# A change to a kernel

A Trainium2 kernel in Tile for eight cores. Each change is traced through the code before it is run; then its result is given, and at the end why.

## The inputs

From the reference program:

~~~python
D_MODEL = 2048
BATCH = 1
SEQ = 256
DEPTH = 2
GRID_W = 64
CTX_LEN = 256
N_MIXERS = 2
MIXER_MLA = 0
MIXER_FOURIER = 1
N_MLA_LAYERS = (DEPTH + 1) // 2
N_FNO_LAYERS = DEPTH // 2
N_HEADS = 16
Q_LORA = 512
KV_LORA = 512
QK_NOPE = 128
QK_ROPE = 64
V_DIM = 128
ROPE_BASE = 10000.0
Q_BLOCK = 128
SM_SCALE = (QK_NOPE + QK_ROPE) ** -0.5
FNO_GROUPS = 8
FNO_GROUP_DIM = D_MODEL // FNO_GROUPS
D_FF = 5632
CONV_W = 3
NORM_EPS = 1e-6
N_MOD = 6
kernel_name = "hybrid_mla_fnet_convffn_dit"
_drawn_inputs = setup_float32
def setup_float32(seed: int = 0) -> dict:
    key = jax.random.key(0)
    ks = jax.random.split(key, 20)
    nrm = jax.random.normal
    f32 = jnp.float32
    D = D_MODEL
    return {
        "x": nrm(ks[0], (BATCH, SEQ, D), f32),
        "c": nrm(ks[1], (BATCH, D), f32),
        "ctx": nrm(ks[2], (BATCH, CTX_LEN, D), f32),
        "c_ctx": nrm(ks[3], (D,), f32),
        "ada_w": nrm(ks[4], (DEPTH, D, N_MOD * D), f32) * D ** -0.5,
        "ada_b": nrm(ks[5], (DEPTH, N_MOD * D), f32) * 0.02,
        "norm1_g": 1.0 + 0.02 * nrm(ks[6], (DEPTH, D), f32),
        "norm2_g": 1.0 + 0.02 * nrm(ks[7], (DEPTH, D), f32),
        "mla_w_dqkv": nrm(ks[8], (N_MLA_LAYERS, D, Q_LORA + KV_LORA + QK_ROPE), f32) * D ** -0.5,
        "mla_q_norm_g": 1.0 + 0.02 * nrm(ks[9], (N_MLA_LAYERS, Q_LORA), f32),
        "mla_kv_norm_g": 1.0 + 0.02 * nrm(ks[10], (N_MLA_LAYERS, KV_LORA), f32),
        "mla_w_uq": nrm(ks[11], (N_MLA_LAYERS, Q_LORA, N_HEADS * (QK_NOPE + QK_ROPE)), f32) * Q_LORA ** -0.5,
        "mla_w_ukv": nrm(ks[12], (N_MLA_LAYERS, KV_LORA, N_HEADS * (QK_NOPE + V_DIM)), f32) * KV_LORA ** -0.5,
        "mla_w_o": nrm(ks[13], (N_MLA_LAYERS, N_HEADS * V_DIM, D), f32) * (N_HEADS * V_DIM) ** -0.5,
        "fno_w": nrm(ks[14], (N_FNO_LAYERS, D, D), f32) * D ** -0.5,
        "ffn_w_up": nrm(ks[15], (DEPTH, D, 2 * D_FF), f32) * D ** -0.5,
        "ffn_conv_w": nrm(ks[16], (DEPTH, CONV_W, 2 * D_FF), f32) * CONV_W ** -0.5,
        "ffn_conv_b": nrm(ks[17], (DEPTH, 2 * D_FF), f32) * 0.02,
        "ffn_w_down": nrm(ks[18], (DEPTH, D_FF, D), f32) * D_FF ** -0.5,
        "final_norm_g": 1.0 + 0.02 * nrm(ks[19], (D,), f32),
    }
def setup_float32(seed=0):
    import zlib
    import numpy as np
    out = dict(_drawn_inputs(seed))
    spreads = {}
    factors = {'norm1_g': 6.941,
     'norm2_g': 2.841,
     'mla_q_norm_g': 8.0,
     'mla_kv_norm_g': 8.0,
     'ffn_conv_b': 3.589,
     'final_norm_g': 2.922}
    for name, (base, spread) in spreads.items():
        noise = np.random.default_rng([zlib.crc32(name.encode()), seed]).standard_normal(out[name].shape)
        drawn = base * np.exp(spread * noise) if base else spread * noise
        out[name] = __import__('jax').numpy.asarray(drawn.astype(out[name].dtype))
    for name, factor in factors.items():
        out[name] = (out[name] * factor).astype(out[name].dtype)
    return out
def setup_inputs():
    return {k: jnp.asarray(v).astype(jnp.bfloat16) for k, v in setup_float32(0).items()}
~~~

## The kernel

This version passes the check below. Parts that the changes do not touch are left out, as marked.

~~~python
import numpy as np
import ml_dtypes
import contextlib
import concourse.bass as bass
import concourse.tile as tile
from concourse import mybir
BF = mybir.dt.bfloat16
F32 = mybir.dt.float32
F16 = mybir.dt.float16
ALU = mybir.AluOpType
ACTF = mybir.ActivationFunctionType
AX = mybir.AxisListType
DEP = mybir.DependencyInfo(mybir.DependencyClass.Sync, mybir.DependencyReason.DATA)
G8 = [list(range(8))]
A8 = ("core_a", "core_b", "hbm")
D = 2048
EPS = 1e-6
DFF = 5632
FF = DFF // 8
SM = 192 ** -0.5
CAP = 1100000
def input_shard_spec():
# ... lines 23 to 35 left out
def _tables():
# ... lines 37 to 58 left out
    C, S = np.cos(th) / 16.0, np.sin(th) / 16.0
# ... lines 60 to 64 left out
class _K:
    def __init__(self, tc, ins, outs):
        self.tc, self.nc, self.ins, self.outs = tc, tc.nc, ins, outs
        self.loads = []
        self.q = []
        self.pending = None
        self.ncoll = 0
    def load(self, out, in_):
        self.q.append((out, in_))
    def mark(self, name):
        self.q.append(name)
    def gate(self, ins, name):
        self.pending = ins
        self.pump(name)
    def pump(self, name):
        while True:
            e = self.q.pop(0)
            if isinstance(e, str):
                assert e == name, (e, name)
                return
            i = self.issue(*e)
            if self.pending is not None:
                self.tc.add_manual_dep(i.ins, self.pending.ins.name, DEP, reason="gate")
                self.pending = None
    def issue(self, out, in_):
# ... lines 90 to 94 left out
        for prev, m in reversed(self.loads):
            tot += m
            if tot > CAP:
                self.tc.add_manual_dep(i.ins, prev.ins.name, DEP, reason="window")
# ... lines 99 to 101 left out
    def coll(self, outs, sems):
        self.ncoll += 1
        return self.tc.collective(replica_groups=G8, shared_outs=outs, sems=sems)
    def run(self):
# ... lines 106 to 111 left out
        with contextlib.ExitStack() as st:
            P = lambda name, bufs=1: st.enter_context(tc.sbuf_pool(name=name, bufs=bufs))
# ... lines 114 to 118 left out
            ET = mybir.EngineType
            with tc.manual_schedule(engines={ET.PE, ET.Activation, ET.DVE, ET.Pool, ET.SP}):
                self.body(early_d, trig_d, late_d)
    def mm(self, shape=(128, 512), dt=F32):
        return self.psp.tile(list(shape), dt, name="mm", tag="mm")
    def sm(self, shape, dt=F32):
        return self.psm.tile(list(shape), dt, name="smt", tag="smt", bufs=2)
    def warm(self, n):
        ps = self.sm([128, 256])
        for _ in range(int(2 * n)):
            self.nc.tensor.matmul(ps[:], self.fill[:, 0:128], self.fill[:], start=True, stop=True)
    def body(self, early_d, trig_d, late_d):
        tc, nc, ins = self.tc, self.nc, self.ins
        cp, wp, tp = self.cp, self.wp, self.tp
        V, A, T, PL = nc.vector, nc.scalar, nc.tensor, nc.gpsimd
        T_ = lambda shape, dt, name, tag=None: cp.tile(list(shape), dt, name=name, tag=tag or name)
# ... lines 135 to 142 left out
        rc_ = T_([32, 128], BF, "rows_c")
        PL.dma_start(out=rc_[0:16, :], in_=ins["c"].rearrange("o (k p) -> (o k) p", p=128))
        PL.dma_start(out=rc_[16:32, :], in_=ins["c_ctx"].rearrange("(k p) -> k p", p=128))
        A.dma_start(out=early[:], in_=early_d[:, :])
        rows = T_([28, 128], BF, "rows")
        rowsB = T_([14, 128], BF, "rowsB")
        PL.dma_start(out=rows[0:4, :], in_=ins["norm1_g"].rearrange("l (t p) -> (l t) p", p=128))
        gpid = PL.partition_id()
        adab = ins["ada_b"].rearrange("l (m f) -> (l m) f", f=2048)
        for t in range(2):
            PL.dma_start(out=rows[4 + 12 * t : 16 + 12 * t, :],
                         in_=adab[:, t * 128 : t * 128 + 1920][:, bass.ds(gpid * 256, 128)])
        self.fill = early
# ... lines 156 to 158 left out
        pls = [wp.tile([128, 8, 192 + 64 * i], F16, name=f"pl{i}", tag=f"dnw{i}", bufs=1) for i in range(2)]
        rc1 = [wp.tile([128, 8, 192 + 64 * i], F16, name=f"rc1{i}", tag="dnw2" if i else "late", bufs=1) for i in range(2)]
        G = {}
        ada = {}
        def load_ada(l, m, halves=None, brk=None):
            if halves:
                hs_ = [wp.tile([128, 8, 256], BF, name="adah", tag=t, bufs=1) for t in halves]
                sl = lambda k: (hs_[k // 8], k % 8)
            else:
                w = wp.tile([128, 16, 256], BF, name="adaw", tag="adaw", bufs=3)
                sl = lambda k: (w, k)
            src = ins["ada_w"][l, :, m * 2048 : (m + 1) * 2048][:, bass.ds(pid * 256, 256)]
            src = src.rearrange("(k p) n -> p k n", p=128)
            for q in range(4):
                t, o = sl(q * 4)
                if q in (brk or {}):
                    self.mark(brk[q])
                if (l, m, q) == (0, 4, 1):
                    self.load(t[:, o : o + 2, :], src[:, 4:6, :])
                    self.mark('c')
                    self.load(t[:, o + 2 : o + 4, :], src[:, 6:8, :])
                else:
                    self.load(t[:, o : o + 4, :], src[:, q * 4 : q * 4 + 4, :])
            ada[l, m] = lambda k, c: sl(k)[0][:, sl(k)[1], c * 128 : (c + 1) * 128]
        load_ada(0, 1)
        wdq = wp.tile([128, 2, 1152], BF, name="wdq", tag="wdq", bufs=1)
        dsrc = ins["mla_w_dqkv"].rearrange("o (t p) n -> p (o t) n", p=128)
        for t in range(2):
            self.load(wdq[:, t, 0:1088], dsrc[:, t, :])
        load_ada(0, 0)
        wuq = wp.tile([128, 4, 512], BF, name="wuq")
        usrc = ins["mla_w_uq"].rearrange("o (t p) n -> p (o t) n", p=128)
        self.load(wuq[:, :, 0:384], usrc)
        wukv = wp.tile([128, 4, 512], BF, name="wukv", tag="wukv", bufs=1)
        ksrc = ins["mla_w_ukv"].rearrange("o (t p) n -> p (o t) n", p=128)
        for q0, n in ((0, 2), (2, 1), (3, 1)):
            self.load(wukv[:, q0 : q0 + n, :], ksrc[:, q0 : q0 + n, :])
            if q0 == 2:
                self.mark('a')
                self.pump('a')
        trig_o = T_([128, 2, 32], F16, "trig_o")
        trig_c = T_([128, 2, 68], F16, "trig_c")
        nc.sync.dma_start(out=trig_c[:], in_=trig_d[:, 512:648].rearrange("p (c n) -> p c n", c=2))
        for i in range(2):
            nc.sync.dma_start(out=trig_o[:, i, :], in_=trig_d[:, i * 256 : (i + 1) * 256][:, bass.ds(pid * 32, 32)])
        def load_col(w, src):
            for q in range(4):
                self.load(w[:, q * 4 : q * 4 + 4, :], src[:, q * 4 : q * 4 + 4, :])
        load_ada(0, 2)
        wo = wp.tile([128, 16, 256], BF, name="wo", tag="wo", bufs=1)
        wsrc = ins["mla_w_o"].rearrange("o (t p) n -> p (o t) n", p=128)
        load_ada(0, 4)
        for q in range(4):
            self.load(wo[:, q * 4 : q * 4 + 4, :], wsrc[:, q * 4 : q * 4 + 4, :])
        up, dn = {}, {}
        dnt = wp.tile([128, 2048], BF, name="dnt")
        def load_up(l, g, marks={}):
            c0, n, vo = ((0, 256, 256), (256, 448, 512))[g]
            w = wp.tile([128, 16, vo + n], BF, name=f"up{g}", tag=f"up{g}", bufs=1)
            wv = w[:].rearrange("p (r t) n -> p t r n", t=2)
            m = (4, 2)[g]
            i = 0
            for t in range(2):
                for r0, h in [(r0, h) for r0 in range(0, 8, m) for h in range(2)] if g or not t else [(r0, h) for h in range(2) for r0 in (0, 4)]:
                        if i in marks:
                            self.mark(marks[i])
                        i += 1
                        src = ins["ffn_w_up"][l][:, h * DFF : (h + 1) * DFF][:, bass.ds(pid * FF + c0, n)]
                        src = src.rearrange("(r t p) n -> p t r n", t=2, p=128)[:, t, r0 : r0 + m, :]
                        if (l, g, i) == (0, 0, 8):
                            self.load(wv[:, t, r0 : r0 + 2, h * vo : h * vo + n], src[:, 0:2])
                            self.mark('e')
                            self.load(wv[:, t, r0 + 2 : r0 + 4, h * vo : h * vo + n], src[:, 2:4])
                        else:
                            self.load(wv[:, t, r0 : r0 + m, h * vo : h * vo + n], src)
            up[l, g] = w
        def load_dn(l):
            src = ins["ffn_w_down"][l]
            ws = []
            for jj in range(3):
                w = wp.tile([128, 2 if jj < 2 else 1, 2048], BF, name="dnw", tag=f"dnw{jj}", bufs=1)
                for q in range(2 if jj < 2 else 1):
                    j = jj * 2 + q
                    for c in range(2):
                        cs_ = slice(c * 1024, (c + 1) * 1024)
                        self.load(w[:, q, cs_], src[j * 128 : (j + 1) * 128, cs_])
                    ws.append(w[:, q, :])
            self.load(dnt[0:64, :], src[640:704, :])
            ws.append(dnt[:])
            dn[l] = ws
        ones = T_([128, 128], BF, "ones")
        V.memset(ones[:], 1.0)
        mhalf = T_([128, 4], F32, "mhalf")
        V.memset(mhalf[:], -0.5)
        ones32 = T_([128, 128], F32, "ones32")
        PL.memset(ones32[:], 1.0)
        sst = T_([128, 4], F32, "sst")
        xsq = T_([128, 4, 256], BF, "xsq", "pT0")
        ssp = T_([128, 8], BF, "ssp")
        ssx = T_([128, 8, 8], BF, "ssx")
        for i in (2, 3, 0, 1):
            A.activation(xsq[:, i, :], xtok[:, i // 2, i % 2, :], ACTF.Square, accum_out=sst[:, i : i + 1])
        cps = self.sm([128, 32], BF)
        T.transpose(cps[:], rc_[:, :], ident[0:32, 0:32])
        cs = T_([128, 16, 2], F16, "cs")
        A.activation(cs[:].rearrange("p k v -> p v k"), cps[:].rearrange("p (v k) -> p v k", v=2), ACTF.Silu)
        A.activation(dum[:, 1:2], dum[:, 2:3], ACTF.Sqrt)
        act = T_([128, 6, 256], BF, "act")
        V.tensor_copy(ssp[:, 0:4], sst[:])
        V.tensor_tensor(ssp[:, 4:8], sst[:], ssp[:, 0:4], ALU.subtract)
        with self.coll([ssx[:]], 1) as cc:
            inc = cc.remote_dma_broadcast_einops(ssx[:], ssp[:], remote_sem=cc.sems[0], repeat="R p f -> S p R f")
            PL.dma_start(out=rowsB[4:8, :], in_=ins["mla_q_norm_g"].rearrange("l (t p) -> (l t) p", p=128))
            PL.dma_start(out=rowsB[8:12, :], in_=ins["mla_kv_norm_g"].rearrange("l (t p) -> (l t) p", p=128))
            PL.dma_start(out=rowsB[0:4, :], in_=ins["norm2_g"].rearrange("l (t p) -> (l t) p", p=128))
            PL.dma_start(out=rowsB[12:14, :], in_=ins["final_norm_g"].rearrange("(t p) -> t p", p=128))
            sel = T_([128, 2, 32], BF, "sel")
            PL.dma_start(out=sel[:], in_=self.sel_d[:, bass.ds(gpid * 64, 64)].rearrange("p (s i) -> p s i", s=2))
            cc.wait_inc(cc.sems[0], inc, acquire=[ssx[:]])
        vec = T_([128, 28], F32, "vec")
        vecB = T_([128, 14], F32, "vecB")
        n1g = lambda l: vec[:, 2 * l : 2 + 2 * l]
        n2g = lambda l: vecB[:, 2 * l : 2 + 2 * l]
        adabv = vec[:, 4:28].rearrange("p (t l m) -> p l m t", t=2, l=2)
        gg = T_([128, 4, 3], F32, "gg")
        v_kv = lambda ap: ap.rearrange("p (g r i) -> p r g i", g=2, r=8)
        v_x = lambda ap: ap.rearrange("p (r i) -> p r i", r=8)
        mods = {}
        gps = {}
        def gemv_mm(l, m, both=False):
            w = ada[l, m]
            n = 2 if both else 1
            ps = self.sm([128, 2, 2])
            for t in range(2):
                for k in range(16):
                    T.matmul(ps[:, t, 0:n], w(k, t), cs[:, k, 0:n],
                             start=k == 0, stop=k == 15)
            gps[l, m] = ps
        def gemv_part(l, m, ks):
            w = ada[l, m]
            if ks[0] == 0:
                gps[l, m] = self.sm([128, 2, 2])
            for t in range(2):
                for k in ks:
                    T.matmul(gps[l, m][:, t, 0:1], w(k, t), cs[:, k, 0:1],
                             start=k == 0 and t == 0, stop=k == 15 and t == 1)
        def gemv_add(l, m, both=False, out=None):
            ps = gps[l, m]
            o = out if out is not None else T_([128, 2, 2], F32, f"mod{l}{m}")
            b = adabv[:, l, m, :]
            if both:
                V.tensor_tensor(o[:], ps[:], b.unsqueeze(2).broadcast_to([128, 2, 2]), ALU.add)
            else:
                V.tensor_tensor(o[:, :, 0], ps[:, :, 0], b, ALU.add)
            mods[l, m] = o
            return o
        def gemv(l, m, both=False, out=None):
            gemv_mm(l, m, both)
            return gemv_add(l, m, both, out)
        def gvec(l, m, g, name, both=False, k=float(D) ** 0.5):
            o = mods[l, m]
            r = T_([128, 2, 2], F32, name)
            gs = T_([128, 2], F32, name + "s")
            V.tensor_scalar(gs[:], g, k, None, ALU.mult)
            for t in range(2):
                n = 2 if both else 1
                V.tensor_scalar(r[:, t, 0:n], o[:, t, 0:n], 1.0, gs[:, t : t + 1], ALU.add, ALU.mult)
            return r
        xps_ = []
        for g in (1, 0):
            xp = self.mm([128, 2, 256], BF)
            for s in range(2):
                for t in range(2):
                    T.transpose(xp[:, t, s * 128 : (s + 1) * 128], xtok[:, g, s, t * 128 : (t + 1) * 128], ident)
            xps_.append(xp)
        gps[0, 1] = self.sm([128, 2, 2])
        for q in range(4):
            for t in range(2):
# ... lines 337 to 341 left out
            if q == 2:
                vps = self.mm([128, 28], BF)
                T.transpose(vps[:], rows[:, :], ident[0:28, 0:28])
                V.tensor_copy(vec[:], vps[:])
# ... lines 346 to 353 left out
        with self.coll([r[:] for r in rc1] + [bpr[:]], 3) as cc:
            def wkv(t, c0):
                return wdq[:, t, c0 : c0 + 128]
            def dq(i, k):
                ev = A.copy if i else V.tensor_copy
                pl = pls[i]
                if k == 0:
                    ps = self.mm([128, 2, 256])
                    for j2 in range(2):
                        j = 2 * i + j2
# ... lines 364 to 368 left out
                else:
                    ps = self.mm()
                    c0 = 512 + (2 * i + k - 1) * 128
                    for t in range(2):
# ... lines 373 to 379 left out
            V.tensor_scalar(r1l[:], sstot[:], 1.0 / D, EPS, ALU.mult, ALU.add)
            PL.tensor_copy(wdq[:, :, 1088:1152], wdq[:, :, 1024:1088])
            PL.tensor_tensor(r1t[:], r1l[:], mhalf[:], ALU.pow)
            incs = []
            for k in range(4):
# ... lines 385 to 399 left out
            def send1(i):
                incs.append(cc.remote_dma_broadcast_einops(rc1[i][:], pls[i][:], remote_sem=cc.sems[i],
                                                           rearrange="R p S f -> S p R f"))
# ... lines 403 to 407 left out
            for v in range(2):
                V.tensor_tensor(shr[:, :, 1 - v], gps[0, 0][:, :, v], adabv[:, 0, 0, :], ALU.add)
            V.tensor_copy(xT[:], xps_[0][:])
            psB = self.sm([128, 14])
            for j in range(4):
                for t in range(2):
                    T.matmul(psB[:, 3 * j : 3 * j + 1], wdq[:, t, j * 128 : (j + 1) * 128], shr[:, t, 1:2],
                             start=t == 0, stop=t == 1)
            for j in range(5):
                c0 = 512 + j * 128
                o = 3 * j + 1 if j < 4 else 12
                for t in range(2):
                    T.matmul(psB[:, o : o + 2], wkv(t, c0), shr[:, t, :], start=t == 0, stop=t == 1)
            self.warm(1.5)
            bp = T_([128, 14], F16, "bp")
            last = V.tensor_copy(bp[:], psB[:])
            self.gate(last, 'c')
            incb = cc.remote_dma_broadcast_einops(bpr[:], bp[:], remote_sem=cc.sems[2], repeat="R p f -> S p R f")
            send1(1)
            inc0, inc = incs
            psRB = self.mm([128, 160])
            for s in range(2):
                T.matmul(psRB[:], ones32[:], dgr[:, s, 0:5, :], start=s == 0, stop=s == 1)
            rb1 = T_([128, 5, 32], F32, "rb1", "pT0")
            V.tensor_copy(rb1[:], psRB[:].rearrange("p (c i) -> p c i", i=32))
            psE = self.sm([96, 1])
            for s in range(2):
                T.matmul(psE[:], dgr[:, s, 5:8, :], ones32[:, 0:1], start=s == 0, stop=s == 1)
            epsr = T_([96, 1], F32, "epsr")
            V.tensor_copy(epsr[:], psE[:])
            qrz = {}
            for h in range(2):
                qrz[h] = T_([128, 256], F16, f"qrz{h}")
                PL.memset(qrz[h][:], 0.0)
            PL.memset(act[64:128, 5, :], 0.0)
            PL.tensor_copy(wuq[:, :, 384:512].rearrange("p j (h f) -> p j h f", h=2),
                           wuq[:, :, 0:384].rearrange("p j (h f) -> p j h f", h=2)[:, :, :, 128:192])
            cvr = T_([8, 1408], BF, "cvr", "S0")
            for (nm, r0, n) in (("ffn_conv_w", 0, 6), ("ffn_conv_b", 6, 2)):
                src = ins[nm]
                src = src.rearrange("l k (h f) -> (l k) h f", h=2) if n == 6 else src.rearrange("l (h f) -> l h f", h=2)
                PL.dma_start(out=cvr[r0 : r0 + n, 0:1280].rearrange("a (h f) -> a h f", h=2),
                             in_=src[:, :, bass.ds(gpid * FF, 640)])
                PL.dma_start(out=cvr[r0 : r0 + n, 1280:1408].rearrange("a (h f) -> a h f", h=2),
                             in_=src[:, :, bass.ds(gpid * FF + 640, 64)])
            cc.wait_inc(cc.sems[0], inc0, acquire=[rc1[0][:]])
            cc.wait_inc(cc.sems[2], incb, acquire=[bpr[:]])
            cc.wait_inc(cc.sems[1], inc, acquire=[rc1[1][:]])
        for i in range(2):
            PL.tensor_tensor(trig[:, i * 256 : (i + 1) * 256].rearrange("p (a b) -> p a b", a=4),
                             trig_c[:, i, 0:4].unsqueeze(2).broadcast_to([128, 4, 64]),
                             trig_c[:, i, 4:68].unsqueeze(1).broadcast_to([128, 4, 64]), ALU.mult)
        load_ada(0, 3)
        load_up(0, 0, {3: 'd'})
        load_up(0, 1)
        load_dn(0)
        load_ada(0, 5)
        load_ada(1, 1)
        load_ada(1, 0)
        late = wp.tile([128, 1536], BF, name="late", tag="late", bufs=1)
        self.load(late[:, 0:512], late_d[:, :])
        fno = wp.tile([128, 16, 256], BF, name="fno", tag="wo", bufs=1)
        load_col(fno, ins["fno_w"].rearrange("o (t p) n -> p (o t) n", p=128))
        load_ada(1, 2, halves=("wdq", "wukv"), brk={1: 'f'})
        load_ada(1, 4, halves=("wuq", "adax"), brk={1: 'g'})
        load_ada(1, 3, brk={1: 'h'})
        load_up(1, 0, {3: 'i'})
        load_up(1, 1)
        load_dn(1)
        load_ada(1, 5)
        self.mark('j')
        rcq = T_([128, 8, 128], F16, "rcq")
        rck = wp.tile([128, 8, 320], F16, name="rck", tag="up1", bufs=1)
        with self.coll([rcq[:], rck[:]], 2) as cc:
            vps = self.sm([128, 14], BF)
            T.transpose(vps[:], rowsB[:, :], ident[0:14, 0:14])
            V.tensor_copy(vecB[:], vps[:])
            for g in range(3):
                base = 4 if g == 0 else 8
                V.tensor_copy(gg[:, :, g], vecB[:, base : base + 4])
            csq = T_([128, 384], BF, "csq")
            cg = T_([128, 12, 32], F16, "cg", "x2")
            m2q = T_([128, 128], F16, "m2q")
            m2k = T_([128, 320], F16, "m2k")
            bs = T_([128, 14], F32, "bs")
            V.tensor_reduce(bs[:], bpr[:].rearrange("p r c -> p c r"), AX.X, ALU.add)
            brb = T_([128, 448], F16, "brb")
            V.tensor_tensor(brb[:, 0:384].rearrange("p (j g i) -> p j g i", j=4, g=3),
                            bs[:, 0:12].rearrange("p (j g) -> p j g", g=3).unsqueeze(3).broadcast_to([128, 4, 3, 32]),
                            rb1[:, 2:5, :].unsqueeze(1).broadcast_to([128, 4, 3, 32]), ALU.mult)
            V.tensor_tensor(brb[:, 384:448].rearrange("p (g i) -> p g i", g=2),
                            bs[:, 12:14].unsqueeze(2).broadcast_to([128, 2, 32]), rb1[:, 3:5, :], ALU.mult)
            psA = [self.mm([128, 192 + 64 * i]) for i in range(2)]
            def rowsum(i):
                for r in range(8):
                    T.matmul(psA[i][:], ident, rc1[i][:, r, :], start=r == 0, stop=False)
            def rowshift(i):
                T.matmul(psA[i][:], ident, brb[:, 192 * i : 448 if i else 192], start=False, stop=True)
                A.activation(csq[:, i * 192 : (i + 1) * 192], psA[i][:, 0:192], ACTF.Square)
            def colgain(i):
                V.tensor_tensor(cg[:, i * 6 : i * 6 + 6, :], psA[i][:, 0:192].rearrange("p (a i) -> p a i", i=32),
                                gg[:, i * 2 : i * 2 + 2, :].rearrange("p j g -> p (j g)").unsqueeze(2).broadcast_to([128, 6, 32]),
                                ALU.mult)
            rowsum(0)
            rowsum(1)
            rowshift(0)
            rowshift(1)
            colgain(0)
            psC = self.sm([96, 1])
            for j in range(4):
                T.matmul(psC[:], csq[:, j * 96 : (j + 1) * 96], ones[:, 0:1], start=j == 0, stop=j == 3)
            krx = T_([128, 32], F16, "krx")
            V.tensor_tensor(krx[:], psA[1][:, 224:256], rb1[:, 1, :], ALU.mult)
            r2l = T_([96, 1], F32, "r2l")
            r2 = T_([96, 1], F32, "r2")
            A.activation(r2l[:], psC[:], ACTF.Sqrt, bias=epsr[:], scale=1.0 / 512)
            A.activation(dum[:, 1:2], dum[:, 2:3], ACTF.Exp)
            psK = self.sm([128, 32])
            T.matmul(psK[:], rotT, krx[:], start=True, stop=True)
            colgain(1)
            V.reciprocal(r2[:], r2l[:])
            dg2 = T_([96, 96], F32, "dg2")
            V.tensor_scalar(dg2[:], ident[0:96, 0:96], r2[:], None, ALU.mult)
            psR = self.mm([128, 96])
            T.matmul(psR[:], ones32[0:96, :], dg2[:], start=True, stop=True)
            V.tensor_tensor(m2k[:, 256:288], psA[1][:, 192:224], rb1[:, 0, :], ALU.mult)
            t3 = T_([128, 2, 32], F32, "t3")
            V.tensor_tensor(t3[:, 0, :], krx[:], trig_o[:, 0, :], ALU.mult)
            V.tensor_tensor(t3[:, 1, :], psK[:], trig_o[:, 1, :], ALU.mult)
            V.tensor_tensor(m2k[:, 288:320], t3[:, 0, :], t3[:, 1, :], ALU.add)
            cgv = cg[:].rearrange("p (j g) i -> p j g i", g=3)
            V.tensor_tensor(m2q[:].rearrange("p (j i) -> p j i", j=4), cgv[:, :, 0, :],
                            psR[:, 0:32].unsqueeze(1).broadcast_to([128, 4, 32]), ALU.mult)
# ... lines 541 to 544 left out
            inck = cc.remote_dma_broadcast_einops(rck[:], m2k[:], remote_sem=cc.sems[1], repeat="R p f -> S p R f")
            PL.memset(dnt[64:128, :], 0.0)
            self.warm(6.5)
            gemv_mm(0, 2)
# ... lines 549 to 552 left out
            qn = {}
            qps = self.mm([128, 256])
            for j in range(4):
                T.matmul(qps[:], wuq[:, j, 384:512], cq(j), start=j == 0, stop=j == 3)
            qr = T_([128, 256], F16, "qr")
            A.activation(qr[:], qps[:], ACTF.Copy, scale=SM)
            def qproj(h):
                ps = self.mm([128, 256])
                for j in range(4):
                    T.matmul(ps[:], wuq[:, j, h * 192 : h * 192 + 128], cq(j), start=j == 0, stop=j == 3)
                qn[h] = T_([128, 256], F16, f"qn{h}")
                A.activation(qn[h][:], ps[:], ACTF.Copy, scale=SM)
            qproj(0)
            rot_ps = self.sm([128, 256])
            T.matmul(rot_ps[:], rotT, qr[:], start=True, stop=True)
            t1 = tp.tile([128, 256], F32, name="t1", tag="a0", bufs=3)
            t2 = tp.tile([128, 256], F32, name="t2", tag="a1", bufs=2)
# ... lines 570 to 578 left out
        def conv_mm():
            cvv = T_([128, 11, 8], F32, "cvv")
            cvp = self.sm([128, 11, 8], BF)
            for ct in range(11):
                o = 1280 if ct == 10 else (ct % 2) * 640 + (ct // 2) * 128
                T.transpose(cvp[:, ct, :], cvr[:, o : o + 128], ident[0:8, 0:8])
            cvp_.append((cvv, cvp))
        def conv_ev():
            cvv, cvp = cvp_[0]
            V.tensor_copy(cvv[:], cvp[:])
            self.cw = lambda l, k, ct: cvv[:, ct, l * 3 + k : l * 3 + k + 1]
            self.cb = lambda l, ct: cvv[:, ct, 6 + l : 7 + l]
            for l in range(2):
                csum[l] = T_([128, 11], F32, f"csum{l}")
                V.tensor_reduce(csum[l][:], cvv[:, :, l * 3 : l * 3 + 3], AX.X, ALU.add)
# ... lines 594 to 596 left out
        for j in range(4):
            PL.tensor_copy(ckvc[:, j, :, :], rck[:, :, j * 64 : j * 64 + 64])
        ckv = lambda j: rck[:, :, j * 64 : j * 64 + 64]
        kn = {}
        def kproj(h):
            ps = self.mm()
            for j in range(4):
                T.matmul(ps[:], wukv[:, j, h * 256 : h * 256 + 128], ckv(j), start=j == 0, stop=j == 3)
            kn[h] = T_([128, 512], F16, f"kn{h}")
            A.copy(kn[h][:], ps[:])
# ... lines 607 to 615 left out
        def scores(b):
            h, qt = b
            ps = self.mm()
            qs = slice(qt * 128, (qt + 1) * 128)
            T.matmul(ps[:], qn[h][:, qs], kn[h][:], start=True, stop=False)
            T.matmul(ps[:], qrz[h][:, qs], rope, start=False, stop=True)
            pss[b] = ps
        def soft1(b):
            nm = tp.tile([128, 1], F32, name="nm", bufs=4)
            V.tensor_reduce(nm[:], pss[b][:], AX.X, ALU.max, negate=True)
            p = tp.tile([128, 512], BF, name="p", bufs=4)
            su = tp.tile([128, 1], F32, name="su", bufs=4)
            A.activation(p[:], pss[b][:], ACTF.Exp, bias=nm[:], accum_out=su[:])
            ps_[b], nms[b] = p, su
        def soft2(b):
            ri = tp.tile([128, 1], F32, name="ri", bufs=4)
            V.reciprocal(ri[:], nms[b][:])
            dgs[b] = tp.tile([128, 128], BF, name="dg", bufs=4)
            PL.tensor_scalar(dgs[b][:], ident, ri[:], None, ALU.mult)
        def soft3(b):
            pt = self.mm([128, 4, 128])
            for kt in range(4):
                T.matmul(pt[:, kt, :], ps_[b][:, kt * 128 : (kt + 1) * 128], dgs[b][:], start=True, stop=True)
            pts[b] = pt
        def soft4(b):
            h, qt = b
            qs = slice(qt * 128, (qt + 1) * 128)
            (A.copy if qt else V.tensor_copy)(pTs[h][:, :, qs], pts[b][:])
        def vproj(kp):
            ps = self.mm([128, 2, 256])
            for k2 in range(2):
                kt = kp * 2 + k2
                for j in range(4):
                    T.matmul(ps[:, k2, :], ckvc[:, j, 2 * kt : 2 * kt + 2, :], vr(j),
                             start=j == 0, stop=j == 3)
            return ps
        def recv_bufs(l):
            return ([T_([128, 8, 258], BF, f"h2r{l}{t}", f"{'BA'[l]}{t}") for t in range(2)], T_([128, 8, 2], BF, f"ssr{l}"))
# ... lines 654 to 662 left out
        def pv(h):
            ops = self.mm([128, 256])
            for kt in range(4):
                T.matmul(ops[:], vt[:, kt, h * 128 : (h + 1) * 128], pTs[h][:, kt, :], start=kt == 0, stop=kt == 3)
            last = (A.copy if h else V.tensor_copy)(om[h][:], ops[:])
            if h:
                self.gate(last, 'e')
            return cc.remote_dma_broadcast_einops(oall[h][:], om[h][:], remote_sem=cc.sems[h],
                                                  repeat="R p f -> S p R f")
# ... lines 672 to 688 left out
        def colproj(w, src, pp, done, mid=None):
            for h in range(2):
                for t in range(2):
                    for r in range(8):
                        T.matmul(pp[t][:], w[:, 2 * r + h, t * 128 : (t + 1) * 128], src[h][:, r, :],
                                 start=h == 0 and r == 0, stop=h == 1 and r == 7)
                    if mid:
                        mid(h, t)
                    if h:
                        done(t)
        cw_ = lambda *a: self.cw(*a)
        cb_ = lambda *a: self.cb(*a)
        def ssq_tok(sq):
            ps = self.sm([128, 2])
            for s in range(2):
                for t in range(2):
                    T.matmul(ps[:, s : s + 1], sq[:, t, s * 128 : (s + 1) * 128], ones[:, 0:1],
                             start=t == 0, stop=t == 1)
            return ps
        def rstd_tok(view, name, root=False):
            tot = T_([128, 2], F32, name + "t")
            V.tensor_reduce(tot[:], view.rearrange("p r s -> p s r"), AX.X, ALU.add)
            r = T_([128, 2], F32, name)
            if root:
                V.reciprocal(r[:], tot[:])
                A.activation(r[:], r[:], ACTF.Sqrt)
                return r
            tote = T_([128, 2], F32, name + "e")
            V.tensor_scalar(tote[:], tot[:], D * EPS, None, ALU.add)
            PL.tensor_tensor(r[:], tote[:], mhalf[:, 0:2], ALU.pow)
            return r
        def ffn(l, proj, g1, res, x, Gm, gate, out, gap1, gap2, gap3, post, late_gate=None, tail=None, stack=None, cc=None):
            pay = [T_([128, 258], BF, f"h2p{l}{t}") for t in range(2)]
            for t in range(2):
                V.memset(pay[t][:, 257:258], 0.0)
            rcv, ssr_ = h2bufs[l]
            rG = T_([128, 2, 256], F32, f"rG{l}", "pT0")
            gG = T_([128, 2, 1], F32, f"gG{l}")
            V.tensor_tensor(gG[:], g1[:, :, 0:1], Gm[:, :, 0:1], ALU.mult)
            for t in range(2):
                V.tensor_scalar(rG[:, t, :], res(t), Gm[:, t, 0:1], None, ALU.mult)
            def shift():
                for t in range(2):
                    V.tensor_copy(pay[t][:, 256:257], mods[l, 3][:, t, 0:1])
            if l == 0:
                shift()
            ssy = T_([128, 2], BF, f"ssy{l}")
            sq = tp.tile([128, 2, 256], BF, name="sqx", tag="sqx")
            with contextlib.ExitStack() as own:
                own, sems = stack, (range(2, 5), range(5, 8))[l]
                pp = [self.mm([128, 256]) for _ in range(2)]
                incs = []
                def done(t):
                    V.scalar_tensor_tensor(pay[t][:, 0:256], pp[t][:], gG[:, t, :], rG[:, t, :], ALU.mult, ALU.add)
                    if l == 1 and t == 0:
                        gemv_part(1, 3, range(12, 16))
                        gemv_add(1, 3)
                        shift()
                    incs.append(cc.remote_dma_broadcast_einops(rcv[t][:], pay[t][:], remote_sem=cc.sems[sems[t]],
                                                               repeat="R p f -> S p R f"))
                    V.scalar_tensor_tensor(x[:, t, :], pp[t][:], g1[:, t, 0:1], res(t), ALU.mult, ALU.add)
                    A.activation(sq[:, t, :], x[:, t, :], ACTF.Square)
                proj(pp, done)
                inc = incs[0]
                self.warm(2)
                ps = ssq_tok(sq)
                self.gate(V.tensor_copy(ssy[:], ps[:]), 'fj'[l])
                inc2 = cc.remote_dma_broadcast_einops(ssr_[:], ssy[:], remote_sem=cc.sems[sems[2]], repeat="R p f -> S p R f")
                for t in range(2):
                    cc.wait_inc(cc.sems[sems[t]], inc, acquire=[rcv[t][:]])
                cc.wait_inc(cc.sems[sems[2]], inc2, acquire=[ssr_[:]])
                own.close()
            for f in gap1:
                f()
            if tail:
                for t in range(2):
                    V.tensor_scalar(xF[:, t, :], x[:, t, :], fg[:, t : t + 1], None, ALU.mult)
            rt = rstd_tok(ssr_[:], f"rf{l}")
            dgf = T_([128, 2, 2, 128], BF, f"dgf{l}", "dgf")
            for s in range(2):
                V.tensor_scalar(dgf[:, 0, s, :], ident, rt[:, s : s + 1], None, ALU.mult)
            for s in range(2):
                V.scalar_tensor_tensor(dgf[:, 1, s, :], ident, rt[:, s : s + 1], dgf[:, 0, s, :], ALU.mult, ALU.subtract)
            sv, ups = {}, {}
            def up_mm(cts, t):
                cts = cts if isinstance(cts, (list, range)) else [cts]
                if t == 0:
                    for ct in cts:
                        ups[ct] = self.mm([128, 257])
                m = (8, 2, 4)[(len(cts) > 1) + (cts[0] == 0 and len(cts) > 1)]
                for r0 in range(0, 8, m):
                    for ct in cts:
                        g, o = (0, (ct % 2) * 256 + (ct // 2) * 128) if ct < 4 else (1, 384 if ct == 10 else (ct % 2) * 512 + (ct // 2 - 2) * 128)
                        for r in range(r0, r0 + m):
                            T.matmul(ups[ct][:], up[l, g][:, 2 * r + t, o : o + 128], rcv[t][:, r, 0:257],
                                     start=t == 0 and r == 0, stop=t == 1 and r == 7)
            up_mm([0, 2, 1, 3], 0)
            up_mm(0, 1)
            rps = self.sm([128, 256])
            for i in range(2):
                T.matmul(rps[:], ones[:], dgf[:, i, :, :].rearrange("p s f -> p (s f)"), start=i == 0, stop=i == 1)
            rb = T_([128, 256], F32, f"rb{l}", "kn1")
            A.copy(rb[:], rps[:])
            st, m0s, a1s = {}, {}, {}
            def conv1(ct):
                ps = ups[ct]
                v = tp.tile([128, 258], F32, name="vt_", bufs=3)
                V.tensor_tensor(v[:, 1:257], ps[:, 0:256], rb[:], ALU.mult)
                V.tensor_scalar(v[:, 0:258:257], ps[:, 256:257].broadcast_to([128, 2]), -1.0, None, ALU.mult)
                bb = tp.tile([128, 1], F32, name="bb", bufs=4)
                V.scalar_tensor_tensor(bb[:], ps[:, 256:257], csum[l][:, ct : ct + 1], cb_(l, ct), ALU.mult, ALU.add)
                a0 = tp.tile([128, 256], F32, name="a0", tag="a0", bufs=3)
                A.activation(a0[:], v[:, 1:257], ACTF.Identity, scale=cw_(l, 1, ct), bias=bb[:])
                if ct < 10:
                    m0s[ct] = tp.tile([128, 256], F32, name="m0", bufs=2)
                    A.activation(m0s[ct][:], v[:, 0:256], ACTF.Copy, scale=cw_(l, 0, ct))
                st[ct] = (v, a0)
            def convp(ct):
                if ct < 10:
                    a1s[ct] = tp.tile([128, 256], F32, name="a1", tag="a1", bufs=2)
                    PL.tensor_tensor(a1s[ct][:], st[ct][1][:], m0s[ct][:], ALU.add)
            def conv2(ct):
                v, a0 = st[ct]
                if ct < 10:
                    a1 = a1s[ct]
                else:
                    a1 = tp.tile([128, 256], F32, name="a1", tag="a1", bufs=2)
                    V.scalar_tensor_tensor(a1[:], v[:, 0:256], cw_(l, 0, ct), a0[:], ALU.mult, ALU.add)
                a2 = tp.tile([128, 256], BF, name="a2", bufs=5)
                V.scalar_tensor_tensor(a2[:], v[:, 2:258], cw_(l, 2, ct), a1[:], ALU.mult, ALU.add)
                sv[ct] = a2
                if ct == 10:
                    sg = tp.tile([64, 256], BF, name="sgt", bufs=1)
                    A.activation(sg[:], a2[64:128, :], ACTF.Silu)
                    sv["g", ct] = sg
                elif ct % 2:
                    sg = tp.tile([128, 256], BF, name="sg", bufs=2)
                    A.activation(sg[:], a2[:], ACTF.Silu)
                    sv["g", ct] = sg
            def conv3(ct):
                if ct == 10:
                    V.tensor_tensor(act[0:64, 5, :], sv[10][0:64, :], sv["g", ct][:], ALU.mult)
                elif ct % 2:
                    V.tensor_tensor(act[:, ct // 2, :], sv[ct - 1][:], sv["g", ct][:], ALU.mult)
            for ct in range(11):
                if ct == 5:
                    PL.tensor_copy(up[l, 1][:, :, 448:512], up[l, 1][:, :, 896:960])
                if ct == 4:
                    up_mm(range(4, 9), 0)
                    up_mm(9, 0)
                    up_mm([4, 5], 1)
                elif ct and ct != 5:
                    up_mm(ct, 1)
                if ct == 9:
                    up_mm(10, 0)
                conv1(ct)
                if ct > 0:
                    convp(ct - 1)
                if ct > 1:
                    conv2(ct - 2)
                if ct > 2:
                    conv3(ct - 3)
            conv2(9)
            conv2(10)
            conv3(9)
            conv3(10)
            yp = T_([128, 8, 256], BF, f"yp{l}0", "S0")
            if l == 0:
                yb = wp.tile([128, 16, 960], BF, name="yrb", tag="up1", bufs=1)
                yb = yb[:].rearrange("p a b -> p (a b)")
                yr, yr1 = (yb[:, i * 2048 : i * 2048 + 2048] for i in range(2))
                yr = yr.rearrange("p (r f) -> p r f", r=8)
                yr1 = yr1.rearrange("p (u r f) -> p u r f", u=2, r=8)
            else:
                yr = T_([128, 8, 256], BF, f"yr{l}0", "B0")[:]
                yr1 = T_([128, 2, 8, 128], BF, f"yr{l}1", "B1")[:]
            yp1 = T_([128, 2, 8, 128], BF, f"yp{l}1", "S1")
            parts = [(yp[:], yr)] + [(yp1[:, u, :, :], yr1[:, u, :, :]) for u in range(2)]
            Wd = dn[l]
            sums = {}
            SL = ((0, slice(0, 256)), (1, slice(0, 128)), (1, slice(128, 256)))
            def ysum_mm(i, s=None):
                sl = SL[i][1]
                cs_ = slice(s * 128, s * 128 + 128) if s is not None else slice(0, sl.stop - sl.start)
                ps = self.mm([128, cs_.stop - cs_.start])
                for r in range(8):
                    T.matmul(ps[:], ident, parts[i][1][:, r, cs_], start=r == 0, stop=r == 7)
                sums[i, s] = (SL[i][0], cs_ if s is not None else sl, ps)
            def ysum_ev(i, s=None):
                t, sl, ps = sums[i, s]
                V.scalar_tensor_tensor(out[:, t, sl], ps[:], gate[:, t, 0:1], x[:, t, sl], ALU.mult, ALU.add)
                post(t, sl)
            def ysum(i, s=None):
                ysum_mm(i, s)
                ysum_ev(i, s)
            with contextlib.ExitStack() as ystack:
                if tail:
                    cc = ystack.enter_context(self.coll([p[1] for p in parts] + tail.outs, 9))
                else:
                    cc = ystack.enter_context(self.coll([p[1] for p in parts] + late_outs(), 9))
                    self.fcc, self.fstack = cc, ystack.pop_all()
                dps, incs = {}, []
                def send(i):
                    incs.append(cc.remote_dma_broadcast_einops(parts[i][1], parts[i][0], remote_sem=cc.sems[i],
                                                               rearrange="R p S f -> S p R f"))
                def down_mm(t, s2, js):
                    if js[0] == 0:
                        dps[s2] = self.mm([128, 2, 256])
                    ps = dps[s2]
                    for q in range(2):
                        f0 = (s2 * 2 + q) * 256 + t * 128
                        for j in js:
                            T.matmul(ps[:, q, :], Wd[j][:, f0 : f0 + 128], act[:, j, :],
                                     start=j == 0 and q == 0, stop=j == 5 and q == 1)
                for js in ((0, 1, 2), (3,)):
                    for s2 in range(4):
                        down_mm(0, s2, js)
                if tail:
                    A.activation(dum[:, 1:2], dum[:, 2:3], ACTF.Sqrt)
                for s2 in range(4):
                    down_mm(0, s2, (4, 5))
                    (V.tensor_copy if s2 % 2 else A.copy)(yp[:, s2 * 2 : s2 * 2 + 2, :], dps[s2][:])
                send(0)
                for u in range(2):
# ... lines 913 to 917 left out
                    for i, (q0, n) in enumerate(((0, 4), (4, 2), (6, 2)) if u else ((0, 4), (4, 4))):
                        ps = self.mm([128, n, 128])
                        for q in range(n):
                            f0 = (q0 + q) * 256 + 128
# ... lines 922 to 926 left out
                    if l == 0 and u == 0:
                        lv = late[:, 0:1024].rearrange("p (t k b) -> p t k b", t=2, b=2)
                        PL.tensor_copy(lv[:, 1, :, 0], lv[:, 0, :, 0])
                        PL.tensor_scalar(lv[:, 1, :, 1], lv[:, 0, :, 1], -1.0, None, ALU.mult)
                    elif l == 0:
                        PL.tensor_scalar(late[:, 1024:1536].rearrange("p (t n) -> p t n", t=2),
                                         late[:, 0:1024].rearrange("p (t n) -> p t n", t=2)[:, :, 256:512], -1.0, None, ALU.mult)
                if l == 0:
# ... lines 935 to 983 left out
        def late_outs():
            fall.extend(T_([128, 8, 256], BF, f"fall{t}", f"B{t}") for t in range(2))
            h2bufs[1] = recv_bufs(1)
            return [ssr[:]] + [f[:] for f in fall] + [r[:] for r in h2bufs[1][0]] + [h2bufs[1][1][:]]
        def mod1(m, g=None):
            def f():
                gemv(1, m)
                if g is not None:
                    G[m] = gvec(1, m, g, f"G{m}b")
            return f
# ... lines 994 to 996 left out
        sqf = tp.tile([128, 2, 256], BF, name="sqx", tag="sqx")
        def hf_ev(t):
            return V.tensor_scalar(hf[:, t, :], x2[:, t, :], G[1][:, t, 0:1], None, ALU.mult)
        def post0(t, sl):
            A.activation(sqf[:, t, sl], x2[:, t, sl], ACTF.Square)
# ... lines 1002 to 1015 left out
        for s in range(2):
            ps = self.mm()
            for t in range(2):
                T.matmul(ps[:], hf[:, t, s * 128 : (s + 1) * 128], csd[:, t, :], start=t == 0, stop=t == 1)
# ... lines 1020 to 1030 left out
        for t in range(2):
            ps = self.mm([128, 256])
            for s in range(2):
                T.matmul(ps[:], abt[t][:, s, 0, :], csd[:, s, 0:256], start=s == 0, stop=False)
# ... lines 1035 to 1057 left out
        sqe = tp.tile([128, 2, 256], BF, name="sqx", tag="sqx")
        gF = T_([128, 2], F32, "gF")
        xF = T_([128, 2, 256], F32, "xF", "pT1")
        def tail_prep():
            gemv(1, 5, out=mod15)
        def post1(t, sl):
            A.activation(sqe[:, t, sl], x4[:, t, sl], ACTF.Square)
        fsp = [T_([128, 2], BF, f"fsp{s}") for s in range(2)]
        fsr = [T_([128, 8, 2], BF, f"fsr{s}") for s in range(2)]
        PC = ((0, 0), (0, 1), (1, 0), (1, 1))
        fp = [T_([128, 128], BF, f"fpay{i}", (None, "om0", "om1", "fm0")[i]) for i in range(4)]
        frA = wp.tile([128, 2, 8, 128], BF, name="frA", tag="wo", bufs=1)
        fr = [frA[:, 0, :, :], frA[:, 1, :, :]]
        fr += [wp.tile([128, 8, 128], BF, name=f"frcv{t}", tag=t, bufs=1)[:] for t in ("late", "wuq")]
# ... lines 1072 to 1075 left out
        class Tail:
            outs = [f[:] for f in fsr] + fr
            def xg(_, e):
                t, sl, ps = e
                V.scalar_tensor_tensor(xg[:, t, sl], ps[:], gF[:, t : t + 1], xF[:, t, sl], ALU.mult, ALU.add)
            def gf(_):
                V.tensor_tensor(gF[:], mod15[:, :, 0], fg[:], ALU.mult)
            def tr(_, i):
                s, t = PC[i]
                tps = self.mm([128, 128], BF)
                T.transpose(tps[:], xg[:, t, s * 128 : s * 128 + 128], ident)
                return tps
            def prep(self_, i):
                A.copy(fp[i][:], self_.tr(i)[:])
            def ev3(_, tps):
                V.tensor_copy(fp[3][:], tps[:])
            def send(_, cc, i):
                fin[i] = cc.remote_dma_broadcast_einops(fr[i], fp[i][:], remote_sem=cc.sems[3 + i], repeat="R p f -> S p R f")
            def ssq_mm(_, s):
                ps = self.sm([128, 1])
                for t in range(2):
                    T.matmul(ps[:], sqe[:, t, s * 128 : (s + 1) * 128], ones[:, 0:1], start=t == 0, stop=t == 1)
                return ps
            def ssq_ev(_, cc, s, ps):
                V.tensor_scalar(fsp[s][:, 0:1], ps[:], D * EPS / 8, None, ALU.add)
                fin[4 + s] = cc.remote_dma_broadcast_einops(fsr[s][:], fsp[s][:], remote_sem=cc.sems[7 + s], repeat="R p f -> S p R f")
            def ssq(self_, cc, s):
                self_.ssq_ev(cc, s, self_.ssq_mm(s))
            def rt1(_, cc, s):
                cc.wait_inc(cc.sems[7 + s], fin[4 + s], acquire=[fsr[s][:]])
                self.tot = T_([128, 1], F32, f"rtlt{s}")
                V.tensor_reduce(self.tot[:], fsr[s][:], AX.XY, ALU.add)
            def rt2(_, s):
                rts[s] = T_([128, 1], F32, f"rtl{s}")
                V.reciprocal(rts[s][:], self.tot[:])
                A.activation(rts[s][:], rts[s][:], ACTF.Sqrt)
            def finish(self_, cc):
                ots = [[T_([128, 4, 256], BF, f"ot{s}{c}", f"{'SA'[c]}{s}") for c in range(2)] for s in range(2)]
                def scale(i, c, act=False):
                    s, t = PC[i]
                    o, f = ots[s][c][:, :, t * 128 : t * 128 + 128], fr[i][:, 4 * c : 4 * c + 4, :]
                    if act:
                        A.activation(o, f, ACTF.Copy, scale=rts[s][:])
                    else:
                        V.tensor_scalar(o, f, rts[s][:], None, ALU.mult)
                def store(s, c):
                    (A if s and c else nc.sync).dma_start(out=od[:, s, 4 * c : 4 * c + 4, :], in_=ots[s][c][:])
                def wait(i):
                    cc.wait_inc(cc.sems[3 + i], fin[i], acquire=[fr[i]])
# ... lines 1125 to 1141 left out
        def shift_part(h, t):
            if (h, t) in ((0, 1), (1, 0)):
                gemv_part(1, 3, range(8, 12) if h else range(8))
        ffn(1, lambda *a: colproj(fno, fall, *a, shift_part), mods[1, 2], lambda t: x2[:, t, :], x3, G[4], mod15, x4,
            [], [], [], post1, tail_prep, Tail(), fstack, fcc)
def kernel(tc: tile.TileContext, ins: dict, outs: list) -> None:
    _K(tc, ins, outs).run()
~~~

## The check

Each version is built for the chip and then run in the instruction-level simulator with its race detector on. The run must end, and the outputs must be finite and agree with the reference within bounds. A version can fail by a data race, a semaphore race, a deadlock, NaN or inf, wrong values, a read of memory that it has not written, or a refusal by the build. The simulator fills memory that was never written with NaN and refuses most reads of bytes that still belong to an earlier tile. Tile gives a tile its slot at its first write; tiles of one tag take their slots in the order in which the code first writes them, while other ready work may be reordered; a deadlock over slots is found when the kernel is built.

## Change 1, to the kernel above

~~~diff
--- before.py
+++ after.py
@@ -225,9 +225,9 @@
                         i += 1
                         src = ins["ffn_w_up"][l][:, h * DFF : (h + 1) * DFF][:, bass.ds(pid * FF + c0, n)]
                         src = src.rearrange("(r t p) n -> p t r n", t=2, p=128)[:, t, r0 : r0 + m, :]
-                        if (l, g, i) == (0, 0, 8):
+                        if (l, g, i) in ((0, 0, 8), (1, 0, 3)):
                             self.load(wv[:, t, r0 : r0 + 2, h * vo : h * vo + n], src[:, 0:2])
-                            self.mark('e')
+                            self.mark('ei'[l])
                             self.load(wv[:, t, r0 + 2 : r0 + 4, h * vo : h * vo + n], src[:, 2:4])
                         else:
                             self.load(wv[:, t, r0 : r0 + m, h * vo : h * vo + n], src)
@@ -471,7 +471,7 @@
         load_ada(1, 2, halves=("wdq", "wukv"), brk={1: 'f'})
         load_ada(1, 4, halves=("wuq", "adax"), brk={1: 'g'})
         load_ada(1, 3, brk={1: 'h'})
-        load_up(1, 0, {3: 'i'})
+        load_up(1, 0)
         load_up(1, 1)
         load_dn(1)
         load_ada(1, 5)
@@ -774,7 +774,7 @@
                 cts = cts if isinstance(cts, (list, range)) else [cts]
                 if t == 0:
                     for ct in cts:
-                        ups[ct] = self.mm([128, 257])
+                        ups[ct] = (self.sm if ct == 10 else self.mm)([128, 257])
                 m = (8, 2, 4)[(len(cts) > 1) + (cts[0] == 0 and len(cts) > 1)]
                 for r0 in range(0, 8, m):
                     for ct in cts:
@@ -831,16 +831,16 @@
                 elif ct % 2:
                     V.tensor_tensor(act[:, ct // 2, :], sv[ct - 1][:], sv["g", ct][:], ALU.mult)
             for ct in range(11):
-                if ct == 5:
-                    PL.tensor_copy(up[l, 1][:, :, 448:512], up[l, 1][:, :, 896:960])
+                if ct in (4, 5):
+                    uv = up[l, 1][:].rearrange("p (r t) n -> p t r n", t=2)[:, ct - 4]
+                    PL.tensor_copy(uv[:, :, 448:512], uv[:, :, 896:960])
                 if ct == 4:
                     up_mm(range(4, 9), 0)
                     up_mm(9, 0)
+                    up_mm(10, 0)
                     up_mm([4, 5], 1)
                 elif ct and ct != 5:
                     up_mm(ct, 1)
-                if ct == 9:
-                    up_mm(10, 0)
                 conv1(ct)
                 if ct > 0:
                     convp(ct - 1)
~~~

### Trace

1. The diff, hunk by hunk.
 (a) In `load_up`, the split load gains `(1, 0, 3)`, and its mark becomes `'ei'[l]`. This touches the layer-1 tile of tag `up0` and the load queue.
 (b) `load_up(1, 0)` loses `{3: 'i'}`.
 (c) `ups[10]` comes from `self.sm` (tag `smt`, 2 slots) instead of `self.mm`.
 (d) The Pool copy of columns 896:960 into 448:512 of `up[l, 1]` is split by plane, at ct 4 and ct 5.
 (e) `up_mm(10, 0)` moves from ct 9 to ct 4, after `up_mm(9, 0)`.

2. Hunk (a), with the loop run by hand. For l=1, g=0: m=4, n=256, vo=256. With t=0 the list is (r0,h) = (0,0), (0,1), (4,0), (4,1). The line `i += 1` precedes the test, so i=3 is the third trip, (4,0).
 It loads `wv[:, 0, 4:6, 0:256]` from `src[:, 0:2]`, marks, then loads `wv[:, 0, 6:8, 0:256]` from `src[:, 2:4]`. `src` already starts at r0=4 and holds 4 rows, so both halves land where the whole one did.
 For l=0 the hit is still i=8, and `'ei'[0]` is 'e'. With g=1 neither tuple can match. Every byte of the tile is still loaded once.

3. Does the mark sequence still satisfy `assert e == name`? The old 'i' stood before the fourth load (index 3), and the new one stands half a load earlier. Only one 'i' is queued, because hunk (b) removes the other; had both remained, the assert would fire.
 The order after 'e' is f, g, h, i, j as before. The gate for 'i' is in left-out lines, but its name and position in the sequence are unchanged.

4. Can the half load now behind 'i' reach its reader late? The reader is `up_mm` in `ffn(1)`, for ct below 4. `self.gate(V.tensor_copy(ssy[:], ps[:]), 'fj'[l])` pumps to 'j', which is queued after `load_dn(1)` and `load_ada(1, 5)`, so the load is issued in the trace before any `up_mm` of layer 1.
 The first write of the tile still occurs before 'i', so the order of first writes in tag `up0` is unchanged. The gate's dependency moves onto the load of rows 6:8, and later loads follow from the same queue. `issue` is partly left out; the printed part only adds dependencies on earlier loads, which point backwards.

5. Hunk (c), the shape. [128, 257] F32 is 1028 bytes per partition, above the 1024 of [128, 256] but within one bank of 2048 bytes, the limit for one matmul output by the Trainium skill's PSUM page. Tile pads PSUM slots to a bank, so the two `smt` slots keep their size and share no bank.
 DVE reads it in `conv1(10)` as `ps[:, 0:256]` and `ps[:, 256:257]`, one PSUM tensor per instruction apart from scalars, as for an `mm` tile. In `bb` the PSUM column is the only PSUM operand; `csum` and `cb_` are in SBUF.

6. Does the `smt` tile block anything while its group is open? It is opened at ct 4 and closed by `up_mm(10, 1)` at ct 10.
 Between these, the printed lines of the loop are `up_mm`, `conv1`, `convp`, `conv2`, `conv3` and the Pool copy of trip 5, and none asks for `self.sm`. The last `smt` tile before is `rps`, evacuated by `A.copy(rb[:], rps[:])`, traced before the loop. The one before it in layer 1, with empty gaps, is the `ssq_tok` tile, read by the `ssy` copy.
 In layer 0 `gap1` can add tiles; its list is left out. The printed `gemv` evacuates at once through `gemv_add`. A tile requested after the loop waits for `conv1(10)`, whose matmuls are already earlier on PE. No cycle follows from printed lines.

7. The accumulation group. `start` is set only at t=0, r=0, and `stop` at t=1, r=7. The start clears `has_written` over the whole bank, so another start in that bank would lose the partial sum. The bank belongs to this tile alone until release, so groups for ct 4 to 9 in `mm` banks do not touch it.

8. The `mm` rotation. At ct 4 the first writes are tiles 4, 5, 6, 7, 8, 9, as before; tile 10 no longer takes an `mm` slot between 9 and `dps[0]`. The following tiles `dps[0..3]` take slots freed by `conv1` of earlier ct values, all traced earlier. One tile fewer in the tag cannot add a wait on a later reader.

9. Hunk (d), the indices. `up[l, 1]` is [128, 16, 960] (vo=512, n=448). The view `p t r n` indexed at ct-4 gives [128, 8, 960], plane t=ct-4, row stride 1920 elements. `up_mm` reads `2 * r + t`, the same rows.
 Trip ct=4 copies rows 0, 2, ..., 14; trip ct=5 rows 1, 3, ..., 15. Together they cover all 16. Operands are SBUF bf16 with the partition in dim 0 at one row, legal for GpSimd. Source 896:960 and destination 448:512 do not overlap.

10. Does `up_mm(10, 0)` read unwritten columns? For ct=10, o=384, so it reads 384:512 of even rows. Columns 384:448 come from the h=0 load; 448:512 are written only by the Pool copy. That copy opens trip ct=4, before `up_mm(10, 0)` in the same trip, for exactly plane 0. The odd rows are copied at ct=5, before `up_mm(10, 1)` at ct=10. Tile records both read-after-write pairs and makes PE wait, so this closes by trace order.

11. Other users of those columns. ct 4..9 read 0:128, 512:640, 128:256, 640:768, 256:384, 768:896. None meets 448:512. The loads write 0:448 and 512:960. The t=1 copy writes other rows than `up_mm(10, 0)` reads.

12. Could PE and Pool wait on each other? Before the ct=4 copy, Pool has `convp(0..2)`, which need `conv1(0..2)` and so `up_mm` of 0 to 2, earlier on PE. The copy itself needs only loads, which also feed `up_mm(range(4,9), 0)`. `convp(3)` comes after and needs `conv1(3)`, whose matmul precedes. The chain only points backwards. `yrb` in tag `up1` is first written after the loop, and its release list contains both copies and the last matmul.

13. Is `rcv[0]` ready for the earlier `up_mm(10, 0)`? Both receive tiles are acquired by `cc.wait_inc` before `gap1`, and ct 0 already reads them. The values are the same sums in the same order over r and t.

14. Weighing. No printed line yields a fault. The riskiest new access is the read of even-row columns 448:512 at ct 4, closed by the plane-0 `PL.tensor_copy` at the head of that trip. The residual risk is the longer-held `smt` slot against left-out layer-0 gap functions, and the left-out parts of `issue`. The forecast is a pass.

Verdict before the run: it passes the check (chance of passing: 89 in 100).

### Result

The version passed the check.

## Why change 1 passed

A near version read memory that it had not written, or went out of bounds:

~~~text
concourse.bass_interp.WorkerFailure: Worker process crashed during simulation: 1 (exit code 1), 2 (exit code 1), 3 (exit code 1), 4 (exit code 1), 5 (exit code 1), 6 (exit code 1), 7 (exit code 1), 8 (exit code 1)
Worker 1 raised RuntimeError: Attempt to read data for sbuf tensor up1_435 (id: 61) accessed memory that's potentially conflicting with
- rck_456 (line 480, id: 82)
(The other workers' errors are in this exception's `raised`, and on stderr.)
~~~

From that version to this one:

~~~diff
--- before.py
+++ after.py
@@ -832,6 +832,7 @@
                     V.tensor_tensor(act[:, ct // 2, :], sv[ct - 1][:], sv["g", ct][:], ALU.mult)
             for ct in range(11):
-                if ct == 5:
-                    PL.tensor_copy(up[l, 1][:, :, 448:512], up[l, 1][:, :, 896:960])
+                if ct in (4, 5):
+                    uv = up[l, 1][:].rearrange("p (r t) n -> p t r n", t=2)[:, ct - 4]
+                    PL.tensor_copy(uv[:, :, 448:512], uv[:, :, 896:960])
                 if ct == 4:
                     up_mm(range(4, 9), 0)
~~~

The easiest place to break was `up_mm(10, 0)`, moved from ct 9 to ct 4. It reads columns 384:512 of the even rows of `up[l, 1]`, and no load fills 448:512: the loads cover 0:448 and 512:960. Only the Pool copy writes those columns. `if ct in (4, 5)` with `[:, ct - 4]` puts the copy of the even rows at the head of trip 4, in program order before that matmul, so Tile makes PE wait. The odd rows are copied in trip 5, before `up_mm(10, 1)` in trip 10.

The near version kept `if ct == 5`, so in trip 4 the matmul met columns that nothing had yet written in that tile. Its message names `up1_435` against `rck_456`. Both use tag `up1`. `rck` takes 8 × 320 × 2 = 5120 bytes at the slot's start. With a row of 1920 bytes, row 0's columns are bytes 896 to 1024 and row 2's 4736 to 4864, both inside it. The message names tiles, not an instruction, but the printed code leaves one reader: the Pool copy reads 896:960 and the matmuls of ct 4 to 9 read other columns, all filled by loads, so only `up_mm(10, 0)` reads 448:512 before the copy. The tile is that of layer 0, since `yrb` takes the slot before the layer-1 tile. In the kernel before the change, `up_mm(10, 0)` at ct 9 followed the whole copy at ct 5.

The deciding rule, a read must follow the write of its bytes, comes from the stated check and the message.

The trace in hindsight. The forecast was right, and step 10 decided it: it names the unwritten columns, their sole writer and the order of copy and matmul; step 9 supplies the rows. Step 6 has one false sentence: "A tile requested after the loop waits for `conv1(10)`". Tag `smt` has 2 slots and `rps` is already evacuated, so the first later tile can take that slot; only the next must wait for `conv1(10)`. The conclusion is unharmed. Steps 3, 4 and 6 lean on left-out lines: the 'i' gate, `issue` and the layer-0 gaps. Step 8 also leans on the unprinted number of `mm` slots. The pass settles these doubts in the simulator; no run on a chip is shown.

To carry over. When a matmul over a tile is moved earlier, find every column it reads that an engine copy, not the load, fills, and check that the copy of exactly those rows is issued before it.
